# A change to a kernel

A Trainium2 kernel in Tile. Each change is traced through the code before it is run; then its result is given, and at the end why.

## The inputs

From the reference program:

~~~python
D_MODEL = 1024
BATCH = 1
SEQ = 512
DEPTH = 4
N_MIXERS = 4
N_A = (DEPTH + 3) // 4
N_B = (DEPTH + 2) // 4
N_C = (DEPTH + 1) // 4
N_D = DEPTH // 4
HEAD_DIM = 64
NORM_EPS = 1e-5
FFN_HIDDEN = ((8 * D_MODEL + 3 * 256 - 1) // (3 * 256)) * 256
RW_HEADS = D_MODEL // HEAD_DIM
RW_N = HEAD_DIM
RW_DECAY_LORA = 64
RW_AAA_LORA = 64
RW_GATE_LORA = 128
RW_GN_EPS = 64e-5
SW_Q_HEADS = 16
SW_KV_HEADS = 2
SW_GROUP = SW_Q_HEADS // SW_KV_HEADS
SW_WINDOW = 128
SW_BLOCK = 128
ROPE_THETA = 10000.0
SG_CHUNK = 128
SG_WIDTH = 2 * D_MODEL
SG_GROUPS = 16
SG_GROUP_DIM = SG_WIDTH // SG_GROUPS
GLA_HEADS = 4
GLA_DK = D_MODEL // 2
GLA_DV = D_MODEL
GLA_HK = GLA_DK // GLA_HEADS
GLA_HV = GLA_DV // GLA_HEADS
GLA_GATE_LORA = 16
GLA_TAU = 16.0
GLA_CHUNK = 64
kernel_name = 'hybrid_interleaved_rwkv7_swa_sgu_gla'
~~~

The reference program's inputs, by name, type and shape:

~~~text
x: float32 [1, 512, 1024]
positions: int32 [1, 512]
norm_mix: float32 [4, 1024]
norm_ffn: float32 [4, 1024]
ffn_w_in: float32 [4, 1024, 5632]
ffn_w_out: float32 [4, 2816, 1024]
norm_final: float32 [1024]
rw_mu: float32 [1, 6, 1024]
rw_w_rkv: float32 [1, 3, 1024, 1024]
rw_w0: float32 [1, 1024]
rw_w1: float32 [1, 1024, 64]
rw_w2: float32 [1, 64, 1024]
rw_a0: float32 [1, 1024]
rw_a1: float32 [1, 1024, 64]
rw_a2: float32 [1, 64, 1024]
rw_g1: float32 [1, 1024, 128]
rw_g2: float32 [1, 128, 1024]
rw_k_k: float32 [1, 1024]
rw_k_a: float32 [1, 1024]
rw_r_k: float32 [1, 16, 64]
rw_gn_g: float32 [1, 1024]
rw_gn_b: float32 [1, 1024]
rw_w_o: float32 [1, 1024, 1024]
sw_w_qkv: float32 [1, 1024, 1280]
sw_b_qkv: float32 [1, 1280]
sw_sinks: float32 [1, 16]
sw_w_o: float32 [1, 1024, 1024]
sw_b_o: float32 [1, 1024]
sg_w_in: float32 [1, 1024, 4096]
sg_b_in: float32 [1, 4096]
sg_ln_g: float32 [1, 2048]
sg_ln_b: float32 [1, 2048]
sg_w_s: float32 [1, 16, 128, 128]
sg_b_s: float32 [1, 16, 128]
sg_w_o: float32 [1, 2048, 1024]
sg_b_o: float32 [1, 1024]
gla_w_in: float32 [1, 1024, 3088]
gla_w_a2: float32 [1, 16, 512]
gla_b_a: float32 [1, 512]
gla_gn_g: float32 [1, 1024]
gla_w_o: float32 [1, 1024, 1024]
~~~

## The kernel

This version passes the check below. Parts that the changes do not touch are left out, as marked.

~~~python
import bisect
import math
import re
from contextlib import ExitStack
import concourse.bass as bass
import concourse.tile as tile
from concourse import mybir
F32 = mybir.dt.float32
F32R = mybir.dt.float32r
I32 = mybir.dt.int32
AF = mybir.ActivationFunctionType
ALU = mybir.AluOpType
AX = mybir.AxisListType
PSUM = bass.MemoryType.PSUM
P = 128
S = 512
D = 1024
KT = D // P
HID = 2816
HT = HID // P
NB = S // P
EPS = 1e-5
SLOTS = 45
PARTS = ((4, 5), (0, 1), (2, 3))
WIDTHS = (512, 512, 512, 512, 384, 384)
TABLES = {AF.Exp: "exp", AF.Ln: "ln", AF.Sigmoid: "sigmoid", AF.Tanh: "tanh", AF.Silu: "silu", AF.Gelu: "gelu", AF.Sin: "sin"}
ALSO = {"exp": ("tanh",), "sigmoid": ("tanh",), "silu": ("sin", "tanh"), "gelu": ("tanh",)}
ORDERS = "ffppcpqcpqqcopcopcoo", "ppcpqcpqqcopcopcoo", "ppcpcpcopcopcoo", "cccococ"
LOCAL = "qqqqqaqaqaqaoaoooaoaoaoo"
FIRST = "v0v00v0v001v00v0vv"
PAIRED = "00110101010101"
EARLY = (("pa", 1), ("iv", 4), ("ew", 4), ("qk", 4), ("pe", 3))
LATE = (("pr", 1), ("mt", 4), ("tok", 3), ("wu", 2), ("vu", 4), ("out", 5))
VECS = ("norm_mix", "rw_mu", "rw_w0", "rw_a0", "rw_k_k", "rw_k_a", "rw_r_k", "rw_gn_g", "rw_gn_b", "norm_ffn", "sw_b_qkv", "sg_b_u", "gla_b_a",
        "sg_ln_g", "sg_ln_b")
class View:
    def __init__(self, buf, dims, p0, lo, steps):
        self.buf, self.dims, self.p0, self.lo, self.steps = buf, dims, p0, lo, steps
# ... lines 39 to 52 left out
    def __getitem__(self, key):
        keys = key if isinstance(key, tuple) else (key,)
        dims, p0, lo = [], self.p0, self.lo
        for i, (n, s) in enumerate(self.dims):
            k = keys[i] if i < len(keys) else slice(None)
# ... lines 58 to 65 left out
    def rearrange(self, pattern, **sizes):
        left, right = [[g.strip("()").split() for g in re.findall(r"\([^)]*\)|\S+", x)] for x in pattern.split("->")]
        at = {}
        for g, (n, s) in zip(left, self.dims):
            known = math.prod(sizes.get(w, 1) for w in g)
            for w in reversed(g):
                m = sizes[w] if w in sizes else n // known
                at[w] = (m, s)
                s *= m
        dims = []
        for g in right:
            n, s = at[g[-1]]
            for w in reversed(g[:-1]):
                assert at[w][0] == 1 or at[w][1] == n * s, pattern
                n *= at[w][0]
            dims.append((n, s))
        return self.derive(dims, lambda t: t.rearrange(pattern, **sizes))
    def unsqueeze(self, axis):
        return self.derive(self.dims[:axis] + [(1, 0)] + self.dims[axis:], lambda t: t.unsqueeze(axis))
    def to_broadcast(self, shape):
        return self.derive([(n, s if n == m else 0) for (m, s), n in zip(self.dims, shape)], lambda t: t.to_broadcast(shape))
# ... lines 87 to 133 left out
    def tile(self, shape, dtype, name):
        b = Buf(self, shape, dtype, name)
        self.bufs_made.append(b)
        dims, s = [], 1
        for n in reversed(shape[1:]):
            dims.insert(0, (n, s))
            s *= n
        return View(b, [(shape[0], 0)] + dims, 0, 0, ())
class Op:
    __slots__ = ("i", "eng", "call", "deps", "outs", "wait", "cost", "lat", "table", "bufs", "ready", "end", "done", "columns", "form", "at", "turn")
# ... lines 144 to 148 left out
class Program:
# ... lines 150 to 156 left out
        self.tensor, self.vector, self.scalar = Engine(self, "PE", nc.tensor), Engine(self, "DVE", nc.vector), Engine(self, "ACT", nc.scalar)
# ... lines 158 to 163 left out
    def add(self, eng, call, cost, lat):
        op = Op()
        op.i, op.eng, op.call, op.cost, op.lat = len(self.ops), eng, call, cost, lat
        op.deps, op.outs, op.table, op.bufs, op.ready, op.end, op.done = {}, [], None, [], 0.0, 0.0, False
# ... lines 168 to 220 left out
        columns = sum(v.free() == 1 and v is not views[0] and n > 1 for v in views)
# ... lines 222 to 244 left out
    def run(self):
# ... lines 246 to 260 left out
        while order < n:
# ... lines 262 to 328 left out
            end = s + cost
# ... lines 330 to 387 left out
    def ahead_of_cold(self, now, s, op, work):
        pool, call, first = self.warm
        free = pool.slots["ps"].free
        t, end = max(s, now["PE"]), s + op.cost
# ... lines 392 to 418 left out
    def count(self, work, span, t, cost, columns):
# ... lines 420 to 423 left out
        part = min(1.0, ((n + 1) * span - t) / cost)
# ... lines 425 to 434 left out
class K:
# ... lines 436 to 439 left out
        self.sm = self.pool("sm", 2)
# ... lines 441 to 462 left out
    def weight_pools(self, raw, part, es=None, **kw):
# ... lines 464 to 497 left out
    def bank(self):
        return self.ps.tile([P, S], F32, name="ps")
# ... lines 500 to 514 left out
    def mm3(self, out, ah, al, bh, bl, start, stop):
        mm = self.nc.tensor.matmul
        mm(out, ah, bh, start=start, stop=False, skip_group_check=True)
        mm(out, ah, bl, start=False, stop=False, skip_group_check=True)
        mm(out, al, bh, start=False, stop=stop, skip_group_check=True)
# ... lines 520 to 536 left out
        runs = [ks[i:i + 2] for i in range(0, len(ks), 2)]
# ... lines 538 to 556 left out
    def finish(self, half, nh):
# ... lines 558 to 560 left out
        for b in bs:
            sq = self.slot()
# ... lines 563 to 612 left out
    def rsqrt(self, y, x):
        nc = self.nc
        n = x.shape[-1]
        t = self.sm.tile([P, 64], F32, name="rs_t")[:, :n]
        nc.vector.tensor_scalar(y.bitcast(I32), x.bitcast(I32), -0.5, float(0x5f3759df), op0=ALU.mult, op1=ALU.add)
        for _ in range(3):
            nc.vector.tensor_mul(t, y, y)
            nc.vector.scalar_tensor_tensor(t, x, -0.5, t, op0=ALU.mult, op1=ALU.mult)
            nc.vector.scalar_tensor_tensor(y, t, 1.5, y, op0=ALU.add, op1=ALU.mult)
    def rcol(self, b0=0, b1=NB):
        nc = self.nc
        ms, col = [self.sm.tile([P, NB], F32, name=n)[:, :b1 - b0] for n in ("ms", "rcol")]
# ... lines 625 to 629 left out
    def token_squares(self):
        nc = self.nc
        ss, ms = self.sm.tile([P, 2 * NB], F32, name="ss2"), self.sm.tile([P, NB], F32, name="ms")
        st, mv = self.lay.tile([P, 2, 6], F32, name="xst"), self.lay.tile([P, 2], F32, name="xmv")
# ... lines 634 to 649 left out
    def rstd(self, ms=None):
        nc = self.nc
        if ms is None:
            col = self.rcol()
        else:
            col = self.sm.tile([P, NB], F32, name="rcol")
# ... lines 656 to 659 left out
        bc = self.slot()
# ... lines 661 to 679 left out
    def ffn(self, i, g_next):
        nc, d = self.nc, self.d
        col = self.rcol()
# ... lines 683 to 687 left out
        for n, part in enumerate(PARTS):
# ... lines 689 to 702 left out
        at = {v: k for k, v in self.LEFT.items()}
# ... lines 704 to 720 left out
    def seven(self, w, W, x, nsub=4):
# ... lines 722 to 730 left out
        def add(a, q):
            for (k, n), t in zip(us, a):
                nc.gpsimd.dma_start(t, w[q][:, k * W:(k + n) * W], accum_op=ALU.add)
        def mm(key, ps, raw, first, last):
            xs = x(key)
            for u, (k0, n) in enumerate(us):
                hi = self.wh.tile([P, 1024], F32R, name="whi")[:, :n * W]
                lo = self.wl.tile([P, 1024], F32R, name="wlo")[:, :n * W]
                if key in ('s7', 'x22') and n > 1:
                    for k in range(n):
                        c = slice(k * W, (k + 1) * W)
                        self.split(raw[u][:, c], hi[:, c], lo[:, c])
                else:
                    self.split(raw[u], hi, lo)
                for b in range(2):
                    for k in range(n):
                        c = slice(k * W, (k + 1) * W)
                        self.mm3(ps[b], *self.pick(xs, k0 + k, b), hi[:, c], lo[:, c], first and k0 + k == 0, last and k0 + k == nsub - 1)
# ... lines 749 to 775 left out
    def hidden(self, w, W, x, col, neg, gs, kh):
        nc = self.nc
        got, gate = {}, {}
        def copy(ps):
            e = [self.slot()[:, :W] for _ in range(2)]
            for b in range(2):
                nc.scalar.copy(e[b], ps[b])
            return e
# ... lines 784 to 848 left out
    def rwkv(self, g, g_next, slots):
# ... lines 850 to 853 left out
        one = lambda name, dt=F32, w=S: self.rw.tile([P, w], dt, name=name)
        vt = [[one(f"v{b}{c}") for c in range(2)] for b in range(NB)]
        twa, tg = one("twa"), one("tg")
        lp = self.pool("lp", 2, inner)
        keep, sel, rs = one("keep"), one("sel", w=46), one("kkrs", w=NB * 16)
# ... lines 859 to 885 left out
        rf, kf = [[t[:, j * S:(j + 1) * S] for t in [keepers.tile([P, 2 * S], F32, name="rk") for _ in range(KT // 2)] for j in range(2)] for _ in range(2)]
        ps = [self.bank() for _ in range(KT)]
        for k in range(KT):
# ... lines 889 to 902 left out
            for n in range(KT):
                c = slice(n * P, (n + 1) * P)
                self.mm3(ps[n], hi[:, 0, c], lo[:, 0, c], *x, k == 0, k == KT - 1)
        for n in range(KT):
            nc.scalar.copy(kf[n], ps[n])
        heads = self.bank()
        for n in range(KT):
            sq = tp.tile([P, S], F32, name="t")
            nc.scalar.activation(sq, kf[n], AF.Square, scale=v['rw_k_k'](n))
            o = n // 4 * 2
            nc.tensor.matmul(heads[n % 4 * 32:n % 4 * 32 + 32], sel[:, 14 - o:46 - o], sq, start=n < 4, stop=n >= 4)
        x = [mixed(0, k) for k in range(KT)]
        for n in range(KT):
            self.gemm(d['rw_w_r'][n], x, lambda ps: nc.scalar.copy(rf[n], ps))
            if n == 1:
                hs = tp.tile([P, S], F32, name="t")
                nc.scalar.copy(hs, heads)
# ... lines 920 to 922 left out
                hc = self.sm.tile([P, NB * 16], F32, name="kkss")
                nc.vector.tensor_scalar(hc.rearrange("p (b x) -> p b x", x=4), ps.rearrange("p (b x) -> p b x", x=32)[:, :, :4], 1e-24, None, op0=ALU.max)
                self.rsqrt(rs, hc)
            if n == 0:
                raw, ps = self.wr.tile([P, 1024], F32, name="wraw"), self.bank()
                nc.sync.dma_start(raw, d['rw_wa1'])
                for k in range(KT):
                    for j, c in enumerate((1, 4)):
                        r = slice(j * 64, j * 64 + 64)
                        nc.tensor.matmul(ps[r], raw[:, k * P + j * 64:k * P + j * 64 + 64], blend(c, k), start=k == 0, stop=k == KT - 1, skip_group_check=True)
                nc.scalar.activation(twa[:64], ps[:64], AF.Tanh)
                nc.scalar.activation(twa[64:], ps[64:], AF.Identity)
            if n == 4:
                lora(5, d['rw_g1'], P, tg, AF.Sigmoid)
        x = [mixed(3, k) for k in range(KT)]
        tall.close()
        cp = self.pool("cp", 1, early)
        mk = cp.tile([P, 7 * 64 + 1], F32, name="mk")
        nc.sync.dma_start(mk, d['rw_masks'])
        m = lambda j: mk[:, j * 64:(j + 1) * 64]
        self.mk = dict(prod=mk[:, :2 * P], low=(m(4), m(5)), b16=m(6), odd=mk[:, 7 * 64:])
# ... lines 944 to 952 stand in the diff
        self.pl = {n: self.pool(n, c, early) for n, c in EARLY}
        parts, late, subs = ExitStack(), ExitStack(), []
        self.pl["et"] = self.pl["mt"] = xp
        def ahead(n):
            cs = slice(n * 256, n * 256 + 256)
            wa, g2 = lp.tile([P, 256], F32, name="wa"), lp.tile([P, 256], F32, name="g2")
# ... lines 959 to 961 left out
            half = slice((n % 2) * 256, (n % 2) * 256 + 256)
            sb = dict(n=n, pairs=(2 * n, 2 * n + 1), cs=cs, wa=wa, g2=g2, v=[vt[b][n // 2][:, half] for b in range(NB)])
            subs.append(sb)
            yield from self.rwkv_prepare(sb, rf, kf, twa, keep, sel, rs, ka1)
            yield
        def solve(n):
            sb = subs[n]
            for hf in range(2):
                self.rwkv_products(sb, hf)
                yield
            yield from self.rwkv_inverse(sb)
            self.rwkv_direct(sb)
            yield
        def values():
            for c in range(2):
                yield from self.tok_runs(d['rw_w_v'], c * S, x, lambda b, ps: nc.scalar.copy(vt[b][c], ps))
        def both(n):
            yield from ahead(n)
            yield from solve(n)
# ... lines 981 to 988 left out
        self.pl["et"] = self.pool("et", 10, parts)
        self.pl.update({m: self.pool(m, c, late, side="right") for m, c in LATE})
        oo = []
        for n in range(4):
            sb = subs[n]
            pair = [keepers.tile([P, 2 * S], F32R, name="rk") for _ in range(2)]
# ... lines 995 to 1001 stand in the diff
                for x in g:
                    pass
        self.load_h()
        self.rwkv_out_proj(oo, 0, 2)
        self.rwkv_out_proj(oo, 2, 4)
        self.rwkv_out_proj(oo, 4, 6)
# ... lines 1008 to 1021 left out
        for nh, (hi, lo) in enumerate(last):
            for b in range(NB):
                ps, t, c = self.bank(), slice(b * P, (b + 1) * P), slice(nh * S, nh * S + S)
                for k, (xh, xl) in enumerate(oo[6:]):
                    w = slice(k * S, (k + 1) * S)
# ... lines 1027 to 1031 left out
    def rwkv_out_proj(self, oo, k0, k1):
        nc = self.nc
        for nh in range(2):
            c, w = slice(nh * S, nh * S + S), []
            for k in range(k0, k1):
                raw, hi, lo = self.part("et"), self.part("et", F32R), self.part("et", F32R)
# ... lines 1038 to 1040 left out
            for pair in ((0, 1), (2, 3)):
                ps = [self.bank() for _ in pair]
                for k in range(k0, k1):
                    xh, xl = oo[k]
                    for o, b in zip(ps, pair):
                        t = slice(b * P, (b + 1) * P)
# ... lines 1047 to 1049 left out
    def part(self, name, dt=F32, w=S):
        p = self.pl[name]
        return p.tile([P, w], dt, name="slot" if p is self.big else name)
    def rwkv_prepare(self, sb, rf, kf, twa, keep, sel, rs, ka1):
        nc, v = self.nc, self.v
        C, G = 64, 2
        NC = S // C
        DEC = math.exp(-0.5)
        col = lambda j: slice(j * P, (j + 1) * P)
        sb['pend'] = pend = self.pl["pe"].tile([P, G, NC], F32, name="pend")
        sb['bonus'] = bonus = self.pl["pe"].tile([P, NB, G, 2], F32, name="bonus")
        sb['qk'], sb['kb'], sb['kn'] = [], [], []
        rs3 = rs.rearrange("p (b j) -> p b j", b=NB)
        ew = []
        for i, p in enumerate(sb['pairs']):
            sw, a = self.part("ew"), self.part("ew")
            ew.append((sw, a))
            for t, q, nm in ((sw, slice(0, 64), 'rw_w0'), (a, slice(64, P), 'rw_a0')):
                ps = self.bank()
                nc.tensor.matmul(ps, sb['wa'][q, col(i)], twa[q], start=True, stop=True)
                nc.scalar.activation(t, ps, AF.Sigmoid, bias=v[nm](p))
        for i, p in enumerate(sb['pairs']):
            sw, a = ew[i]
            qk, kb = [self.hp.tile([P, 2 * S], F32, name="h") if sb['n'] == 1 else self.keepers.tile([P, 2 * S], F32, name="rk") if sb['n'] == 2
                      else self.part("qk", w=2 * S) for _ in range(2)]
            sb['qk'].append(qk)
            sb['kb'].append(kb)
            outer = lambda t: t.rearrange("p (b x c) -> p b x c", b=NB, x=4)[:, :, 0:4:3, :]
            inner = lambda t: t.rearrange("p (b x c) -> p b x c", b=NB, x=4)[:, :, 1:3, :]
            nat = lambda t: t.rearrange("p (b x c) -> p b x c", b=NB, x=2)
            e, ei, kk, wide = [self.part("et") for _ in range(4)]
            kn = sw
            nc.vector.tensor_tensor_scan(sw, keep, sw, 0.0, op0=ALU.mult, op1=ALU.add)
            nc.scalar.activation(e, sw, AF.Exp, scale=-DEC)
            nc.scalar.activation(ei, sw, AF.Exp, scale=DEC)
            nc.scalar.copy(wide.rearrange("p (b h d) -> p b h d", b=NB, h=2), rs3[:, :, p % 4 * 4 + p // 4 * 2:p % 4 * 4 + p // 4 * 2 + 2].unsqueeze(3).to_broadcast([P, NB, 2, 64]))
            nc.vector.tensor_copy(pend[:, i, :], self.blocks(e, NC)[:, :, C - 1])
            ps = self.bank()
            for b in range(NB):
                nc.tensor.transpose(ps[:, col(b)], wide[:, col(b)], self.ident)
            nc.vector.scalar_tensor_tensor(kk, kf[p], v['rw_k_k'](p), ps, op0=ALU.mult, op1=ALU.mult)
            nc.vector.tensor_mul(inner(qk)[:, :, :, 1:], nat(kk)[:, :, :, 1:], nat(e)[:, :, :, :C - 1])
            nc.vector.tensor_copy(inner(qk)[:, :, :, 0], nat(kk)[:, :, :, 0])
# ... lines 1093 to 1102 stand in the diff
        for i in range(G):
            for b in range(NB):
                nc.tensor.matmul(ps[b * 32:(b + 1) * 32, :P], sel[:, 14 - 2 * i:46 - 2 * i], sb['kn'][i][:, col(b)], start=i == 0, stop=i == G - 1)
        row = self.part("et")
        nc.scalar.copy(row[:, :P], ps[:, :P])
        ps = self.bank()
        nc.tensor.transpose(ps[:, :P], row[:, :P], self.ident)
        nc.vector.tensor_copy(bonus.rearrange("p b g h -> p b (g h)"), ps[:, :P].rearrange("p (b x) -> p b x", b=NB)[:, :, :4])
    def rwkv_products(self, sb, hf):
        nc, mk = self.nc, self.mk
        two = lambda t: t.rearrange("p (b c) -> p b c", b=2)
        if hf == 0:
            sb['pr'] = self.part("pr" if sb['n'] % 2 else "pa", w=8 * S)
        for i in range(2):
            ps = [self.bank(), self.bank()]
            for c in range(4):
                t = slice((hf * 4 + c) * P, (hf * 4 + c + 1) * P)
# ... lines 1120 to 1127 stand in the diff
    def rwkv_inverse(self, sb):
        nc, mk = self.nc, self.mk
        col = lambda j: slice(j * P, (j + 1) * P)
        zx = self.part("et")
        zx4 = zx.rearrange("p (t x u) -> p t x u", t=16, x=2)
        z = sb['pr']
        z3 = z.rearrange("p (u t) -> p t u", u=16)
        for k in range(4):
            r, o = slice(k * 32, k * 32 + 32), k % 2 * 32 + (P if k < 2 else 64)
            turn = lambda t: t.rearrange("p t u -> p u t")
            nc.scalar.copy(turn(zx4[r, :, 0, :]), turn(z3[r, o:o + 16, :]))
            nc.scalar.activation(turn(zx4[r, :, 1, :]), turn(z3[r, o + 16:o + 32, :]), AF.Identity, scale=mk['odd'][r])
# ... lines 1140 to 1154 stand in the diff
        halves = [(slice(0, 64), j) for j in range(8)], [(slice(64, P), j) for j in range(8)]
        blocks = [x for pair in zip(*halves) for x in pair]
        part = lambda t, r, j: t[r, j * 64:(j + 1) * 64]
        sb['inv'] = [None, None]
        yield
        def invert(k):
            zk = lambda r, j: z[r, k * 2048 + j * 256 + (64 if r.start else P):][:, :64]
            t0, u = self.part("mt"), self.part("mt")
            t5 = t0.rearrange("p (u k x j) -> p u k x j", u=8, k=2, x=2)
            for e in range(2):
                nc.vector.tensor_mul(t5[:, :, e], tu[:, k * 8:k * 8 + 8], b16[:, e].unsqueeze(1).to_broadcast([P, 8, 2, 16]))
            for lv in range(2):
                if lv == 0:
                    nc.vector.transpose(u, t0)
                else:
                    t0 = self.part("mt")
                    nc.vector.transpose(t0, u)
                yield
                ps = self.bank()
                for r, j in blocks:
                    nc.tensor.matmul(part(ps, r, j), zk(r, j), part(t0, r, j), start=True, stop=True)
                q = self.low[lv][k]
                for o in ((0, 32), (0,))[lv]:
                    c = slice(o, o + 16 * (lv + 1))
                    nc.scalar.activation(eight(q)[:, :, c], eight(ps)[:, :, c], AF.Identity, scale=mk['low'][lv][:, o:o + 1])
                yield
                ps = self.bank()
                for r, j in blocks:
                    nc.tensor.matmul(part(ps, r, j), part(q, r, j), part(u, r, j), start=True, stop=True)
                u2 = self.part("iv" if lv else "mt")
                nc.vector.tensor_add(u2, u, ps)
                u = u2
                yield
            sb['inv'][k] = u
        steps = [invert(k) for k in range(2)]
        for i, k in enumerate(PAIRED):
            next(steps[int(k)], None)
            if i % 7 == 6:
                yield
    def rwkv_direct(self, sb):
        nc = self.nc
        for i in range(2):
            ps = [self.bank() for _ in range(2)]
            for bb in range(2):
                kt, tp = self.part("mt"), self.bank()
                for j in range(4):
                    t = (bb * 4 + j) * P
                    nc.tensor.transpose(tp[:, j * P:(j + 1) * P], sb['qk'][i][:, t:t + P], self.ident)
                nc.scalar.copy(kt, tp)
                for b in range(2):
                    for h in range(2):
                        for c, ru in ((0, slice(64, P)), (1, slice(0, 64))):
                            o, j = (b * 2 + c) * P + h * 64, i * 4 + h * 2 + b
                            nc.tensor.matmul(ps[c][h * 64:(h + 1) * 64, (bb * 2 + b) * 64:(bb * 2 + b + 1) * 64], kt[ru, o:o + 64],
                                             sb['inv'][bb][ru, j * 64:(j + 1) * 64], start=True, stop=True)
            inner = sb['qk'][i].rearrange("p (b x c) -> p b x c", b=NB, x=4)
            for c in range(2):
                nc.scalar.copy(inner[:, :, 1 + c, :], ps[c][:, :NB * 64].rearrange("p (b c) -> p b c", b=NB))
    def rwkv_chain(self, sb, tg):
        nc, mk = self.nc, self.mk
        C, G, W = 64, 2, 256
        col = lambda j: slice(j * P, (j + 1) * P)
        hc = lambda i, h: slice(i * P + h * 64, i * P + (h + 1) * 64)
        mm = lambda *a, **k: nc.tensor.matmul(*a, skip_group_check=True, **k)
# ... lines 1219 to 1225 stand in the diff
            pc = lambda i, h, c, q: sb['pr'][:, (b // 2) * 2048 + unit(i, h) * 256 + c * P + q * 64:][:, :64]
            inv = lambda i, h: sb['inv'][b // 2][:, unit(i, h) * 64:(unit(i, h) + 1) * 64]
            ab, xb = self.bank(), self.bank()
            for i, h in heads:
                for c, (rv, ru) in enumerate(halves):
                    mm(ab[ru, hc(i, h)], pc(i, h, c, 1 - c)[rv], sb['v'][b][rv, hc(i, h)], start=i + h == 0, stop=True)
            w1 = self.part("wu", w=W)
            nc.scalar.copy(w1, ab[:, :W])
            for i, h in heads:
                for c, (rv, ru) in enumerate(halves):
                    mm(xb[:, c * W:(c + 1) * W][ru, hc(i, h)], inv(i, h)[ru], w1[ru, hc(i, h)], start=i + h == 0, stop=False)
            tok = self.part("tok")
            ps = self.bank()
            for c in range(2):
                for i in range(G):
                    nc.tensor.transpose(ps[:, col(c * 2 + i)], sb['kb'][i][:, col(b * 2 + c)], self.ident)
            nc.scalar.copy(tok, ps)
            if b % 2 == 0:
                y = self.part("out")
            vus = []
            for c, (rv, ru) in enumerate(halves):
                last = b == NB - 1 and c == 1
                x = xb[:, c * W:(c + 1) * W]
# ... lines 1249 to 1275 stand in the diff
                    mm(xb[rv, hc(i, h)], pc(i, h, c, c), vus[c][:, hc(i, h)], start=False, stop=True)
            nc.scalar.copy(y[:, (b % 2) * W:(b % 2 + 1) * W], xb[:, :W])
# ... lines 1278 to 1303 stand in the diff
                for j in range(2):
                    nc.tensor.transpose(t[:, (i * 2 + j) * P:(i * 2 + j + 1) * P], x[:, j * W + i * P:j * W + (i + 1) * P], self.ident)
        o = self.part("out")
        for i, p in enumerate(sb['pairs']):
            c = slice(i * W, (i + 1) * W)
            nc.tensor.matmul(gt[:, c], sb['g2'][:, i * P:(i + 1) * P], tg[:, hf * W:(hf + 1) * W], start=True, stop=True)
            nc.scalar.activation(o[:, c], yt[:, c], AF.Identity, scale=self.v['rw_gn_g'](p), bias=self.v['rw_gn_b'](p))
        nc.vector.tensor_add(o, o, bt)
        nc.vector.tensor_mul(o, o, gt)
        for i in range(2):
            self.split(o[:, i * W:(i + 1) * W], sb['oo'][i][0][:, hf * W:(hf + 1) * W], sb['oo'][i][1][:, hf * W:(hf + 1) * W])
    def row(self, ap, n=S):
# ... lines 1316 to 1320 left out
    def swa(self, g_next):
# ... lines 1322 to 1333 left out
        def project(n, dst):
            def ev(ps):
                nc.vector.tensor_mul(dst, ps, rbc)
                nc.scalar.activation(dst, dst, AF.Identity, bias=v['sw_b_qkv'](n))
# ... lines 1338 to 1349 left out
        for j in range(2):
            for o in range(2):
                nc.scalar.copy(kd[j][o * 64:(o + 1) * 64, :], kk[j * 64:(j + 1) * 64, :])
# ... lines 1353 to 1367 left out
        def part(kv):
            for nh in range(2):
                c = slice(nh * S, nh * S + S)
                w = [self.weights(d['sw_w_o'].rearrange("(k p) n -> p k n", p=P)[:, k:k + 2, c], 2, S) for k in (kv * 4, kv * 4 + 2)]
                for b in range(NB):
                    ps, t = self.bank(), slice(b * P, (b + 1) * P)
                    for i in range(4):
                        hi, lo = w[i // 2]
                        self.mm3(ps, oo[kv * 4 + i][0][:, t], oo[kv * 4 + i][1][:, t], hi[:, i % 2, :], lo[:, i % 2, :], i == 0, i == 3)
                    nc.vector.tensor_add(self.h[b][:, c], ps, self.h[b][:, c])
                    if kv and b % 2:
                        self.finish(b // 2, nh)
                    yield
# ... lines 1381 to 1391 left out
    def attend(self, kv, b, q, kd, vt, sink, mask, oo):
# ... lines 1393 to 1398 left out
        mx, nm, sm, se = [self.sm.tile([P, 8], F32, name=n) for n in ("mx", "nm", "smx", "se")]
# ... lines 1400 to 1430 left out
        for kb in range(lo, 2):
# ... lines 1432 to 1444 left out
    def sgu(self, g_next):
# ... lines 1446 to 1451 left out
        for half, nh in ((0, 0), (0, 1), (1, 1)):
# ... lines 1453 to 1461 left out
        col, rbc = self.rstd()
        self.begin(g_next)
        st = self.lay.tile([P, NB, 4, 6], F32, name="st")
# ... lines 1465 to 1508 left out
        var = self.lay.tile([P, NB], F32, name="var")
        rs = self.lay.tile([P, NB], F32, name="lrs")
# ... lines 1511 to 1522 left out
        for hf in range(2):
# ... lines 1524 to 1596 left out
    def halves(self, y, gs, kh, half):
        W = y[0].shape[-1]
# ... lines 1599 to 1607 left out
    def gla(self, g_next):
        nc, d, v = self.nc, self.d, self.v
        H, DV, C = 4, 256, 64
        NC = S // C
# ... lines 1612 to 1617 left out
        col, rbc = self.rstd()
# ... lines 1619 to 1622 left out
        for half in range(2):
# ... lines 1624 to 1628 left out
        qk, q, at, kt, ebs = {}, [], [], [], []
# ... lines 1630 to 1674 left out
        for hd in range(H):
# ... lines 1676 to 1683 left out
        for b in range(NB):
            po = [self.bank(), self.bank()]
            ss, rs = self.sm.tile([P, H], F32, name="ss"), self.sm.tile([P, H], F32, name="grs")
# ... lines 1687 to 1715 left out
            for hd in range(H):
                o = po[hd // 2][:, half(hd)]
                sq = self.slot()
                nc.scalar.activation(sq[:, :DV], o, AF.Square, accum_out=ss[:, hd:hd + 1])
            nc.vector.tensor_scalar(ss, ss, 1.0 / DV, EPS, op0=ALU.mult, op1=ALU.add)
            self.rsqrt(rs, ss)
            y = yy[b]
            for hd in range(H):
                cs = slice((hd % 2) * DV, (hd % 2 + 1) * DV)
                nc.vector.scalar_tensor_tensor(y[hd // 2][:, cs], po[hd // 2][:, cs], rs[:, hd:hd + 1], gn[hd // 2][:, cs],
                                               op0=ALU.mult, op1=ALU.mult)
        gs, gt = {}, {}
        def gate(half, c, ps, scale):
            for b in range(2):
                t = half * 2 + b
                nc.scalar.activation(gt[half, c][b], ps[b], AF.Silu, scale=scale[:, t:t + 1])
                nc.vector.tensor_mul(yy[t][c], yy[t][c], gt[half, c][b])
            self.halves([yy[half * 2 + b][c] for b in range(2)], gs, c, half)
        two = lambda: [self.slot() for _ in range(2)]
        for name, ps in self.seven(d['gla_w_p'][2], S, x):
            if name in ('m1', 'm5'):
                e = gt[(0, 0) if name == 'm1' else (1, 1)] = two()
                for b in range(2):
                    nc.scalar.copy(e[b], ps[b])
            elif name == 'm4':
                gt[1, 0] = two()
                gate(1, 0, ps, col)
            else:
# ... lines 1744 to 1749 left out
                if name != 'm3':
                    gate(*key, gt[key], neg if key[1] else col)
        self.out_fast(d['gla_w_o'], 4, lambda key: self.left_of(gs, key), True)
    def store(self):
        nc = self.nc
        for half in range(2):
            col = self.rcol(half * 2, half * 2 + 2)
            for j in range(2):
                b = half * 2 + j
                l, r = self.h[b][:, :S], self.h[b][:, S:]
                nc.vector.scalar_tensor_tensor(l, l, col[:, j:j + 1], self.g[0], op0=ALU.mult, op1=ALU.mult)
                nc.scalar.activation(r, r, AF.Identity, scale=col[:, j:j + 1])
                nc.sync.dma_start(self.d['out'][b * P:(b + 1) * P, :], self.h[b])
def consts():
    import numpy as np
    i = np.arange(P)
    freq = (10000.0 ** (-2.0 * (i % 32) / 64)).astype(np.float32).reshape(P, 1)
    s, t = i[:, None], i[None, :]
    s6, t6 = s % 64, t % 64
    even, odd = np.where(t < 64, s6 <= t6, s6 < t6), np.where(t < 64, s6 < t6, s6 <= t6)
    c = t[:, :64]
    low = [(s6 // (2 * m) == c // (2 * m)) & (s6 % (2 * m) >= m) & (c % (2 * m) < m) for m in (16, 32)]
# ... lines 1772 to 1778 stand in the diff
    out, r = {}, 0
    for k in VECS:
        m = n.get(k, 8)
        if r < P < r + m:
            r = P
        out[k] = r, m
        r += m
    return out
def arrays(inputs):
    import numpy as np
    a = {n: np.ascontiguousarray(inputs[n]) for n in _INS}
    a.update(consts())
    def groups(w, n=P):
        k, m = w.shape
        return np.ascontiguousarray(w.reshape(k // P, P, m // n, n).transpose(2, 1, 0, 3)).reshape(m // n, P, k // P * n)
    a['x_t'] = np.ascontiguousarray(a['x'][0].T)
    a['x'] = a['x'][0]
    a['norm_final'] = a['norm_final'].reshape(1, D)
    vecs = np.zeros((2 * P, P), np.float32)
    for n, (r, m) in vec_rows().items():
        src = inputs['sg_b_in'][:, :2048] if n == 'sg_b_u' else inputs[n]
        vecs[r:r + m] = np.asarray(src).reshape(m, P)
    a['vecs'] = vecs
    def quarters(w, rows, cols, W):
        n = rows[1] - rows[0]
        t = [w[r:r + n, c:c + W].reshape(n // P, P, W).transpose(1, 0, 2).reshape(P, -1) for c in cols for r in rows]
        return np.stack(t)
    w_in, w_out = a.pop('ffn_w_in'), a.pop('ffn_w_out')
    starts = [sum(WIDTHS[:j]) for j in range(7)]
    block = lambda w, j: quarters(w, (0, D // 2), (starts[j], HID + starts[j]), WIDTHS[j])
    a['ffn_w_a'] = np.stack([np.stack([block(w, j) for j in range(4)]) for w in w_in])
    a['ffn_w_b'] = np.stack([np.stack([block(w, j) for j in (4, 5)]) for w in w_in])
    part = lambda w, p: quarters(w, (starts[p[0]], starts[p[1]]), (0, S), S)
    a['ffn_o_a'] = np.stack([np.stack([part(w, p) for p in PARTS[1:]]) for w in w_out])
    a['ffn_o_b'] = np.stack([part(w, PARTS[0]) for w in w_out])
    rkv = a.pop('rw_w_rkv')[0]
    a['rw_w_r'], a['rw_w_k'], a['rw_w_v'] = groups(rkv[0]), np.ascontiguousarray(rkv[1]), np.ascontiguousarray(rkv[2])
    a['rw_g1'] = groups(a['rw_g1'][0])[0]
    a['rw_wa1'] = groups(np.concatenate([a.pop('rw_w1')[0], a.pop('rw_a1')[0]], 1))[0]
# ... lines 1818 to 1821 left out
    a['sg_w_u'], a['sg_w_v'] = groups(w[:, :2048]), np.stack([quarters(w, (0, S), (c, c + S), S) for c in (2048, 3072)])
    a['sg_w_o'] = np.stack([quarters(a['sg_w_o'], (r, r + S), (0, S), S) for r in (0, D)])
    w = a.pop('gla_w_in')[0]
    half = (0, D // 2)
    a['gla_w_p'] = np.stack([quarters(w, half, (c, c + S), S) for c in (0, 1024, 2048)])
    a['gla_w_o'] = quarters(a['gla_w_o'], half, (0, S), S)
    pad = np.zeros((D, 32), np.float32)
    pad[:, :16] = w[:, 3072:]
    a['gla_w_al'] = groups(pad, 32)[0]
    a['gla_w_a4'] = np.zeros((P, S), np.float32)
# ... lines 1832 to 1848 left out
    for n, st in enumerate(stages):
# ... lines 1850 to 1884 left out
~~~

## The check

Each version is built for the chip and then run in the instruction-level simulator with its race detector on. The run must end, and the outputs must be finite and agree with the reference within bounds. A version can fail by a data race, a semaphore race, a deadlock, NaN or inf, wrong values, a read of memory that it has not written, or a refusal by the build. The simulator fills memory that was never written with NaN and refuses most reads of bytes that still belong to an earlier tile. Tile gives a tile its slot at its first write; tiles of one tag take their slots in the order in which the code first writes them, while other ready work may be reordered; a deadlock over slots is found when the kernel is built.

## Change 1, to the kernel above

~~~diff
--- before.py
+++ after.py
@@ -944,9 +944,7 @@
         ka1 = cp.tile([P, KT], F32, name="ka1")
         for p in range(KT):
             nc.vector.tensor_scalar(ka1[:, p:p + 1], v['rw_k_a'](p), -1.0, 1.0, op0=ALU.mult, op1=ALU.add)
-        self.st = [[cp.tile([P, 256], F32, name=f"st{c}{j}") for j in range(2)] for c in range(2)]
-        for t in self.st[0] + self.st[1]:
-            nc.gpsimd.memset(t, 0.0)
+        self.st = [[cp.tile([P, P], F32, name=f"st{c}{j}") for j in range(2)] for c in range(2)]
         self.low = [[cp.tile([P, S], F32, name=f"low{lv}{k}") for k in range(2)] for lv in range(2)]
         for t in self.low[0] + self.low[1]:
             nc.gpsimd.memset(t, 0.0)
@@ -995,7 +993,7 @@
             sb['oo'] = [tuple(t[:, i * S:(i + 1) * S] for t in pair) for i in range(2)]
             oo += sb['oo']
             chain, other = self.rwkv_chain(sb, tg), solve(n + 1) if n < 3 else iter(())
-            out = (self.rwkv_out(sb, hf, sb['y'][hf], tg) for hf in range(2))
+            out = self.rwkv_norm(sb, tg, ((0, 1),) if n < 3 else ((0,), (1,)))
             for x in ORDERS[n]:
                 next({'c': chain, 'o': out, 'p': other, 'f': first[n], 'q': first[n + 1]}[x], None)
             for g in (first[n], chain, other, out):
@@ -1093,10 +1091,10 @@
             nc.scalar.activation(kn, a, AF.Identity, scale=v['rw_k_a'](p), bias=ka1[:, p:p + 1])
             nc.vector.tensor_mul(a, a, ei)
             nc.vector.scalar_tensor_tensor(inner(kb), nat(kk), -1.0, nat(a), op0=ALU.mult, op1=ALU.mult)
-            nc.vector.tensor_mul(kn, kn, kf[p])
+            nc.gpsimd.tensor_mul(kn, kn, kf[p])
             nc.vector.tensor_mul(outer(kb), nat(kn), nat(ei))
             nc.vector.scalar_tensor_tensor(kn, rf[p], v['rw_r_k'](p), kn, op0=ALU.mult, op1=ALU.mult)
-            nc.vector.tensor_mul(outer(qk), nat(rf[p]), nat(e))
+            nc.gpsimd.tensor_mul(outer(qk), nat(rf[p]), nat(e))
             sb['kn'].append(kn)
             yield
         ps = self.bank()
@@ -1120,8 +1118,6 @@
                 for h in range(2):
                     q = slice(h * 64, (h + 1) * 64)
                     nc.tensor.matmul(ps[h][:, c * P:(c + 1) * P], sb['kb'][i][q, t], sb['qk'][i][q, t], start=c == 0, stop=True, skip_group_check=True)
-            kb = sb['kb'][i][:, hf * S:(hf + 1) * S].rearrange("p (c x) -> p c x", c=4)
-            nc.vector.tensor_mul(kb, kb, sb['pend'][:, i, hf * 4:hf * 4 + 4].unsqueeze(2).to_broadcast([P, 4, P]))
             for h in range(2):
                 j = hf * 4 + i * 2 + h
                 nc.vector.tensor_mul(two(sb['pr'][:, j * S:(j + 1) * S]), two(ps[h]), mk['prod'].unsqueeze(1).to_broadcast([P, 2, 2 * P]))
@@ -1140,15 +1136,22 @@
         n, tt, tmp = self.part("et"), self.part("et"), self.part("et")
         nc.sync.dma_start(tt, self.d['rw_eye'])
         nc.vector.transpose(n, zx)
-        n2, t4 = n.rearrange("p (t b m) -> p t b m", t=16, b=2), tt.rearrange("p (j b i) -> p b j i", j=16, b=2)
-        n1 = zx[:, :256].rearrange("p (t m) -> p t m", t=16)
+        n2 = n.rearrange("p (t b m) -> p t b m", t=16, b=2)
+        n1, t1, x1 = [t.rearrange("p (t m) -> p t m", m=m) for t, m in ((zx[:, :256], 16), (tt[:, :256], 16), (tt[:, 272:336], 8))]
         nc.vector.tensor_add(n1, n2[:, :, 0, :], n2[:, :, 1, :])
-        for i in range(1, 16):
-            w = tmp[:, :i * i].rearrange("p (j m) -> p j m", j=i)
-            nc.vector.tensor_mul(w, n1[:, i, :i].unsqueeze(1).to_broadcast([P, i, i]), t4[:, 0, :i, :i])
-            nc.vector.tensor_reduce(t4[:, 0, :i, i], w, axis=AX.X, op=ALU.add)
-        nc.scalar.copy(t4[:, 1], t4[:, 0])
-        nc.vector.transpose(n, tt)
+        nq, tq = [t[:, :272].rearrange("p (q x) -> p q x", q=2)[:, :, :P].rearrange("p q (t m) -> p q t m", t=8) for t in (zx, tt)]
+        for i in range(1, 8):
+            w = n[:, :2 * i * i].rearrange("p (q j m) -> p q j m", q=2, j=i)
+            nc.vector.tensor_mul(w, nq[:, :, i, :i].unsqueeze(2).to_broadcast([P, 2, i, i]), tq[:, :, :i, :i])
+            nc.vector.tensor_reduce(tq[:, :, :i, i], w, axis=AX.X, op=ALU.add)
+        w = n.rearrange("p (j i m) -> p j i m", j=8, i=8)
+        eights = [P, 8, 8, 8]
+        nc.vector.tensor_mul(w, n1[:, 8:, :8].unsqueeze(1).to_broadcast(eights), t1[:, :8, :8].unsqueeze(2).to_broadcast(eights))
+        nc.vector.tensor_reduce(x1, w, axis=AX.X, op=ALU.add)
+        nc.vector.tensor_mul(w, t1[:, 8:, 8:].rearrange("p m i -> p i m").unsqueeze(1).to_broadcast(eights), x1.unsqueeze(2).to_broadcast(eights))
+        nc.vector.tensor_reduce(t1[:, :8, 8:], w, axis=AX.X, op=ALU.add)
+        nc.scalar.copy(tmp.rearrange("p (j b i) -> p j b i", j=16, b=2), t1.unsqueeze(2).to_broadcast([P, 16, 2, 16]))
+        nc.vector.transpose(n, tmp)
         tu = n.rearrange("p (j x u) -> p u x j", j=16, x=2)
         b16 = mk['b16'].rearrange("p (k x j) -> p k x j", k=2, x=2)
         eight = lambda t: t.rearrange("p (u c) -> p u c", u=8)
@@ -1219,7 +1222,7 @@
         lo, hi = slice(0, 64), slice(64, P)
         halves = (lo, hi), (hi, lo)
         heads = [(i, h) for i in range(G) for h in range(2)]
-        block = lambda t, h: t.rearrange("p (g x c) -> p g x c", g=G, x=2)[h * 64:(h + 1) * 64, :, h, :]
+        half = lambda i: slice(i * 64, (i + 1) * 64)
         st, sb['y'] = None, []
         for b in range(NB):
             unit = lambda i, h: i * 4 + h * 2 + b % 2
@@ -1249,27 +1252,29 @@
                 vu = self.part("vu", w=W)
                 vus.append(vu)
                 nc.scalar.copy(vu[rv], sb['v'][b][rv])
+                end = lambda i: sb['pend'][:, i, 2 * b + c:2 * b + c + 1]
                 if not last:
-                    pb = self.bank()[:, :W]
+                    pb = self.bank()[:, :P]
                     if st is not None:
-                        sp = self.part("wu", w=W)
+                        sp = self.part("wu", w=W)[:, :P]
                         for i in range(G):
-                            nc.scalar.activation(sp[:, col(i)], st[:, col(i)], AF.Identity, scale=sb['pend'][:, i, 2 * b + c:2 * b + c + 1])
+                            nc.scalar.activation(sp[:, half(i)], st[:, half(i)], AF.Identity, scale=end(i))
                 if st is not None:
                     for i in range(G):
                         q = sb['qk'][i][:, col(b * 2 + c)]
-                        mm(x[ru, col(i)], q[:, ru], st[:, col(i)], start=False, stop=False)
-                        mm(xb[rv, col(i)], q[:, rv], st[:, col(i)], start=c == 1 and i == 0, stop=False)
+                        for h, r in enumerate(halves[0]):
+                            mm(x[ru, hc(i, h)], q[r, ru], st[r, half(i)], start=False, stop=False)
+                            mm(xb[rv, hc(i, h)], q[r, rv], st[r, half(i)], start=c == 1 and i + h == 0, stop=False)
                 nc.scalar.copy(vu[ru], x[ru])
                 if not last:
                     for i, h in heads:
-                        mm(pb[halves[0][h], hc(i, h)], tok[:, hc(c * 2 + i, h)], vu[:, hc(i, h)], start=i == 0, stop=True)
+                        mm(pb[halves[0][h], half(i)], tok[:, hc(c * 2 + i, h)], vu[:, hc(i, h)], start=i == 0, stop=True)
                     ns = self.st[sb['n'] % 2][c]
-                    for h in range(2):
+                    for i in range(G):
                         if st is None:
-                            nc.vector.tensor_copy(block(ns, h), block(pb, h))
+                            nc.vector.tensor_scalar(ns[:, half(i)], pb[:, half(i)], end(i), None, op0=ALU.mult)
                         else:
-                            nc.vector.tensor_add(block(ns, h), block(pb, h), block(sp, h))
+                            nc.vector.scalar_tensor_tensor(ns[:, half(i)], pb[:, half(i)], end(i), sp[:, half(i)], op0=ALU.mult, op1=ALU.add)
                     st = ns
             for i, h in heads:
                 for c, (rv, ru) in enumerate(halves):
@@ -1278,26 +1283,37 @@
             if b % 2:
                 sb['y'].append(y)
             yield
-    def rwkv_out(self, sb, hf, y, tg):
+    def rwkv_norm(self, sb, tg, turns):
         nc = self.nc
-        H, W = 8, 256
+        H = 8
         hd = lambda t: t.rearrange("p (h c) -> p h c", h=H)
-        bc = lambda t, n=H: t.unsqueeze(2).to_broadcast([P, n, 64])
-        mean, var, rs = [self.sm.tile([P, H], F32, name=n) for n in ("gmean", "gvar", "grs8")]
-        sq, bv = self.part("out"), self.part("out")
+        bc = lambda t: t.unsqueeze(2).to_broadcast([P, H, 64])
+        for turn in turns:
+            var, rs = [self.sm.tile([P, 2 * H], F32, name=n)[:, :H * len(turn)] for n in ("gvar", "grs8")]
+            part = lambda t, j: t[:, j * H:(j + 1) * H]
+            for j, hf in enumerate(turn):
+                y, sq, mean = sb['y'][hf], self.part("out"), self.sm.tile([P, H], F32, name="gmean")
+                nc.vector.tensor_reduce(mean, hd(y), axis=AX.X, op=ALU.add)
+                nc.vector.tensor_scalar(mean, mean, 1.0 / 64, None, op0=ALU.mult)
+                nc.gpsimd.tensor_sub(hd(y), hd(y), bc(mean))
+                nc.scalar.activation(sq, y, AF.Square)
+                nc.vector.tensor_reduce(part(var, j), hd(sq), axis=AX.X, op=ALU.add)
+                if hf != turn[-1]:
+                    yield
+            nc.vector.tensor_scalar(var, var, 1.0 / 64, 64e-5, op0=ALU.mult, op1=ALU.add)
+            self.rsqrt(rs, var)
+            for j, hf in enumerate(turn):
+                nc.vector.tensor_mul(hd(sb['y'][hf]), hd(sb['y'][hf]), bc(part(rs, j)))
+                self.rwkv_out(sb, hf, tg)
+            yield
+    def rwkv_out(self, sb, hf, tg):
+        nc, y = self.nc, sb['y'][hf]
+        W = 256
+        bv = self.part("out")
         for j in range(2):
-            b = hf * 2 + j
-            bo = sb['bonus'][:, b].rearrange("p g h -> p (g h)")
             four = lambda t: t.rearrange("p (h c) -> p h c", h=4)
-            nc.gpsimd.tensor_mul(four(bv[:, j * W:(j + 1) * W]), four(sb['v'][b]), bc(bo, 4))
-        nc.vector.tensor_reduce(mean, hd(y), axis=AX.X, op=ALU.add)
-        nc.vector.tensor_scalar(mean, mean, 1.0 / 64, None, op0=ALU.mult)
-        nc.vector.tensor_sub(hd(y), hd(y), bc(mean))
-        nc.scalar.activation(sq, y, AF.Square)
-        nc.vector.tensor_reduce(var, hd(sq), axis=AX.X, op=ALU.add)
-        nc.vector.tensor_scalar(var, var, 1.0 / 64, 64e-5, op0=ALU.mult, op1=ALU.add)
-        self.rsqrt(rs, var)
-        nc.vector.tensor_mul(hd(y), hd(y), bc(rs))
+            bo = sb['bonus'][:, hf * 2 + j].rearrange("p g h -> p (g h)")
+            nc.gpsimd.tensor_mul(four(bv[:, j * W:(j + 1) * W]), four(sb['v'][hf * 2 + j]), bo.unsqueeze(2).to_broadcast([P, 4, 64]))
         yt, bt, gt = [self.bank() for _ in range(3)]
         for t, x in ((yt, y), (bt, bv)):
             for i in range(2):
@@ -1772,7 +1788,7 @@
     masks = [even, odd] + low + [s6 // 16 == c // 16, (s % 32 >= 16)]
     masks = np.concatenate([m.astype(np.float32) for m in masks], axis=1)
     f = np.arange(S)
-    eye = np.broadcast_to((f // 32 == f % 16).astype(np.float32), (P, S)).copy()
+    eye = np.broadcast_to((f // 16 == f % 16).astype(np.float32), (P, S)).copy()
     return {'rw_masks': masks, 'rw_eye': eye, 'rope_freq': freq}
 def vec_rows():
     n = dict(norm_mix=32, rw_mu=48, norm_ffn=32, sw_b_qkv=10, sg_b_u=16, gla_b_a=4, sg_ln_g=16, sg_ln_b=16)
~~~

### Trace

**Step 1. Inventory, in diff order.**
- `self.st`: four tiles shrink from [128,256] to [128,128], and their zero memset goes.
- `out`: a generator `rwkv_norm` replaces two calls. Turns are `((0,1),)` for n<3 and `((0,),(1,))` for n=3.
- `rwkv_prepare`: two products move to `nc.gpsimd`.
- `rwkv_products`: the scaling of `kb` by `pend` goes.
- `rwkv_inverse`: 16x16 substitution becomes two 8x8 ones plus an off-diagonal block, in `zx`, `tt`, `n`, `tmp` (tag `et`).
- `rwkv_chain`: compact state. State matmuls contract 64 rows per head into bank `xb`; `pb` and `sp` are 128 wide; `end(i)` scales at eviction.
- `rwkv_norm`/`rwkv_out`: tags `out` and `sm`, with `gvar` and `grs8` 16 wide.
- `rw_eye`: `f // 32` becomes `f // 16`.

**Step 2. Is the unzeroed state read before it is written?**
At b=0, c=0 `st is None`, so no state matmul and no `sp` run. Then `ns[:, half(i)]` is written for i=0 and 1, columns 0:64 and 64:128, on all 128 partitions. Later reads `st[r, half(i)]` stay inside those columns. The old off-diagonal zero blocks no longer exist. Closed by the two `ns` writes.

**Step 3. Does moving the decay keep the values?**
Formerly `kb` chunk `hf*4+c` was multiplied by `pend[:, i, hf*4+c]`, per partition (h, d). Now `pb[halves[0][h], half(i)]` has partition h*64+d, and `end(i)` is `pend[:, i, 2*b+c]`, the same chunk. The new state is pb·end + st·end. `scalar_tensor_tensor` reads one PSUM tensor (`pb`), a [128,1] pointer and SBUF `sp`, which is legal for the vector engine. In `pb`, `start=i == 0` fires once for h=0 (partitions 0-63) and once for h=1 (64-127); for i=1 the other 64 columns have clear bits and overwrite. Values agree.

**Step 4. The inverse.**
`t[:, :272]` split in two has stride 136 = 8·16+8, so q=1 begins at row 8, column 8. The largest element the loop uses for q=1 is 136+7·16+7=255, below 256.
- i=1: w is 2 elements; T[0,1] = N[1,0]·T[0,0].
- i=4: w is 2·16=32 elements.
- i=7: w is 98 of 512 elements.

`rw_eye` supplies a 16x16 identity at 0:256 and zeros above. `x1` occupies 272:336 and is fully written by the first reduction before being read. With T[j,m]=inv[m,j], x1[j,i] is the sum of N[8+i,m]·T[j,m], which is (N21·A)[i,j]. The second product uses T[8+m,8+i]=B[i,m], so `t1[:, :8, 8:]` receives (B·N21·A)[i,j], the correct lower block. `w` fills 8·8·8=512 elements of `n`, whose former content was consumed by the `n1` add. `tmp` is written whole, 16·2·16=512, before `nc.vector.transpose(n, tmp)`. This is right.

**Step 5. GPSIMD operands.**
`kn`, `kf[p]`, `qk`, `rf[p]`, `e`, `y` and `mean` are SBUF tiles, so the rule that GPSIMD cannot touch PSUM is kept. Each access stays on its own partitions. Cross-engine order comes from tracked tile dependencies.

**Step 6. Does `rwkv_norm` read `sb['y'][hf]` too early, or run out of `out` slots?**
In ORDERS[0], three `c` precede the first `o`, so y[0] (appended after b=1) exists. The fourth `c` comes before the second `o`, giving y[1]. ORDERS[1] and ORDERS[2] agree. ORDERS[3], `cccococ`, normalises hf=0 after three chain steps and hf=1 after four.

First writes to `out`, 5 slots: y0, y1, sq0, sq1, bv0, then o0, bv1, o1. By o0, sq0 and sq1 are spent after their reductions. Even if slots rotated, o0 would need y0, whose transposes come earlier, and bv1 would need y1, whose transposes into `yt` do not depend on bv1. No cycle appears. `gvar` halves are both written before `rsqrt`, whose `rs_t` holds 64 columns against 16.

**Step 7. Accumulation bits in `xb`.**
The `inv` matmuls start the high half at c=0 and the low half at c=1. At state c=1, `start=c == 1 and i + h == 0` clears the high half after `vu[ru]` for c=0 was copied out. It writes 64 columns; the other three (i,h) find clear bits and overwrite. For c=0 the low half's columns 0:256 have clear bits. The values accumulate as before.

**Step 8. Which array rows write which quadrants of `xb`?**
The old state matmul contracted all 128 rows: `q[:, ru]`, `st[:, col(i)]`. The new one runs, for h=0 with r=0:64 and then h=1 with r=64:128:
`mm(x[ru, hc(i, h)], q[r, ru], st[r, half(i)], ...)` and `mm(xb[rv, hc(i, h)], q[r, rv], st[r, half(i)], ...)`.

First trip with a state is b=0, c=1: rv=64:128, ru=0:64. For i=0 the issue order is:
1. rows 0-63 to partitions 0-63, columns 256:320
2. rows 0-63 to partitions 64-127, columns 0:64
3. rows 64-127 to partitions 0-63, columns 320:384
4. rows 64-127 to partitions 64-127, columns 64:128

`xb` is one 2 KiB bank. Items 1 and 3 are different row tiles writing the same bank and quadrants, as are 2 and 4. Each streams 64 columns. Is disjointness of columns enough? The Trainium skill's PSUM page says no: two TensorE writes from different row tiles of one tiling mode into one bank and quadrant collide, and software must order them. Does queue order close it? Program order on the PE does not keep concurrent row tiles apart, and Tile supplies only queue order between two TensorE instructions. No other engine's access lies between the h=0 and h=1 matmuls, and no wait on an earlier matmul is written there.

**Step 9. Do the older 64-row matmuls already do this?**
In `ab`, rows `rv` go to `ru`: rows 0-63 only to partitions 64-127, and the reverse. The `inv` matmuls send `ru` to `ru`. `rwkv_products` gives each `q` its own `ps[h]`; `rwkv_direct` gives each `ru` its own `ps[c]`. In all of these, no quadrant of a bank gets two row tiles. The new loop is the first printed place that mixes them, at b=0 c=1 and on every later trip with a state.

**Step 10. Weighing.**
Arithmetic, slots, generator order and operand legality hold as far as printed. The lines of the scheduler that order the PE are left out. What remains is the row-tile collision in `xb`, present on the first state matmuls of the first chain. The forecast is a PSUM bank conflict reported as a race. The doubt is whether the detector sees two matmuls of one engine as unordered.

Verdict before the run: it fails with a data race (chance of passing: 38 in 100).

### Result

The version failed with a data race.

~~~text
PsumBankConflict: PSUM bank conflict (core 0): PE WRITE(ps_1979) and the earlier PE WRITE(ps_1979) both use PSUM bank 5, partitions 0-31, and nothing orders them: the earlier instruction is PE instruction #1013 and engine PE is only synchronized with PE instructions through #991. PSUM collision: two Tensor Engine matmuls from different row tiles (stationary operands at SBUF partitions 0 and 64, tiling mode 64x64) write the same PSUM bank quadrant (partitions 0-63 and 0-63) without ordering. The PE array runs different row tiles of one tiling mode concurrently; on trn2 this is NRT error 1004 (PSUM_COLLISION) at 4 or more fp32 columns per matmul and silently wrong sums at 1-2 columns.
Prior Instruction I-2090 :  PE Matmult out=[dt.float32@ps_1979_set+256:[[512, 64], [1, 64]]] in=[dt.float32@st00_2036_set:[[128, 64], [1, 64]], dt.float32@qk_1303_set+128:[[1024, 64], [1, 64]]] start_tensor_calc=False stop_tensor_calc=False tile_size=(64, 64) tile_position=(0, 0) 
Current Instruction I-2092 :  PE Matmult out=[dt.float32@ps_1979_set+320:[[512, 64], [1, 64]]] in=[dt.float32@st00_2036_set+8192:[[128, 64], [1, 64]], dt.float32@qk_1303_set+65664:[[1024, 64], [1, 64]]] start_tensor_calc=False stop_tensor_calc=False tile_size=(64, 64) tile_position=(64, 0) 
~~~

## Trying a fix

Step 8 already found this fault: I-2090 is the h=0 state product, writing `x[ru, hc(0, 0)]`, and I-2092 its h=1 twin. Both write partitions 0-63 of `ps_1979`. Contracting all 128 rows again over zero off-diagonal blocks removes both row-tile pairs; the decay stays at eviction.

~~~diff
--- before.py
+++ after.py
@@ -945,5 +945,7 @@
         for p in range(KT):
             nc.vector.tensor_scalar(ka1[:, p:p + 1], v['rw_k_a'](p), -1.0, 1.0, op0=ALU.mult, op1=ALU.add)
-        self.st = [[cp.tile([P, P], F32, name=f"st{c}{j}") for j in range(2)] for c in range(2)]
+        self.st = [cp.tile([P, 256], F32, name=f"st{c}") for c in range(2)]
+        for t in self.st:
+            nc.gpsimd.memset(t, 0.0)
         self.low = [[cp.tile([P, S], F32, name=f"low{lv}{k}") for k in range(2)] for lv in range(2)]
         for t in self.low[0] + self.low[1]:
@@ -1257,23 +1259,23 @@
                     pb = self.bank()[:, :P]
                     if st is not None:
-                        sp = self.part("wu", w=W)[:, :P]
+                        sp = self.part("wu", w=W)
                         for i in range(G):
-                            nc.scalar.activation(sp[:, half(i)], st[:, half(i)], AF.Identity, scale=end(i))
+                            nc.scalar.activation(sp[:, col(i)], st[:, col(i)], AF.Identity, scale=end(i))
                 if st is not None:
                     for i in range(G):
                         q = sb['qk'][i][:, col(b * 2 + c)]
-                        for h, r in enumerate(halves[0]):
-                            mm(x[ru, hc(i, h)], q[r, ru], st[r, half(i)], start=False, stop=False)
-                            mm(xb[rv, hc(i, h)], q[r, rv], st[r, half(i)], start=c == 1 and i + h == 0, stop=False)
+                        mm(x[ru, col(i)], q[:, ru], st[:, col(i)], start=False, stop=False)
+                        mm(xb[rv, col(i)], q[:, rv], st[:, col(i)], start=c == 1 and i == 0, stop=False)
                 nc.scalar.copy(vu[ru], x[ru])
                 if not last:
                     for i, h in heads:
                         mm(pb[halves[0][h], half(i)], tok[:, hc(c * 2 + i, h)], vu[:, hc(i, h)], start=i == 0, stop=True)
-                    ns = self.st[sb['n'] % 2][c]
-                    for i in range(G):
+                    ns = self.st[c]
+                    for i, h in heads:
+                        r = halves[0][h]
                         if st is None:
-                            nc.vector.tensor_scalar(ns[:, half(i)], pb[:, half(i)], end(i), None, op0=ALU.mult)
+                            nc.vector.tensor_scalar(ns[r, hc(i, h)], pb[r, half(i)], end(i)[r], None, op0=ALU.mult)
                         else:
-                            nc.vector.scalar_tensor_tensor(ns[:, half(i)], pb[:, half(i)], end(i), sp[:, half(i)], op0=ALU.mult, op1=ALU.add)
+                            nc.vector.scalar_tensor_tensor(ns[r, hc(i, h)], pb[r, half(i)], end(i)[r], sp[r, hc(i, h)], op0=ALU.mult, op1=ALU.add)
                     st = ns
             for i, h in heads:
~~~

The state products again use the full-row form that passed before, and the off-diagonal blocks stay zero because only diagonal blocks are rewritten. Two state tiles of 256 columns occupy the same total as four of 128, so pool space does not grow. Sharing them between chains adds tracked waits only, since one chain is recorded completely before the next. `pb` stays compact. The remaining risk is a fault elsewhere in the change that this race hid. Chance of passing: 86 in 100.

The patched version passed the check.

The run confirms that the full-row state products clear the conflict and expose no second fault in the check; the patched version was not run on a chip. The patch cures the fault. It gives up the compact `st` and `sp` and their two evictions per step for four. Sharing `self.st[c]` between chains orders more than the fault needs, and no run tested that hunk alone. No other printed line needs mending.

## Why change 1 failed

The rule that decides is on the Trainium skill's PSUM page: two row tiles of one tiling mode must not write one bank and quadrant without an order between them, and disjoint columns do not help.

Before the change, each state product contracted all 128 rows at once over a block-diagonal state, so the two heads never formed two row tiles.

A run on a chip would fail too: at 64 columns, the page's measured case of four or more gives error 1004.

The trace in hindsight. Step 8 decided it, and step 9 rightly set the older 64-row matmuls apart.

Two details are false. Step 4, "The largest element the loop uses for q=1 is 136+7·16+7=255": at i=7 the slice `:i` stops at column 6, so it is 136+112+6=254. Step 6 lists the `out` writes as "y0, y1, sq0, sq1, bv0, then o0, bv1, o1"; that holds for n<3 only. With turns `((0,), (1,))` the order is y0, y1, sq0, bv0, o0, sq1, bv1, o1. Neither touches the fault.

The result settles step 10's doubt: the detector does treat two matmuls of one engine as unordered when they come from different row tiles of one tiling mode and write one bank and quadrant. The patched version also bears out step 3: the decay applied at eviction passes the check.

To carry over. When a full 128-row matmul is split into per-head 64-row ones, list for each PSUM bank and quadrant the start rows of every stationary operand; two different row tiles of one tiling mode there collide unless ordered, even at disjoint columns.
